# A change to a kernel

A Trainium2 kernel in raw Bass for eight cores. Each change is traced through the code before it is run; then its result is given, and at the end why.

## The inputs

From the reference program:

~~~python
D_MODEL = 1024
BATCH = 1
SEQ = 1024
DEPTH = 1
N_HEADS_A = 16
N_KV_A = 2
HEAD_DIM_A = 64
GROUP_A = N_HEADS_A // N_KV_A
CMP_BLOCK = 32
CMP_STRIDE = 16
CMP_HIDDEN = 128
SEL_BLOCK = 64
SEL_TOPK = 16
WINDOW = 512
Q_BLOCK = 128
N_HEADS_R = 4
KEY_DIM_R = 128
VAL_DIM_R = 256
RET_CHUNK = 128
D_FF = ((8 * D_MODEL + 767) // 768) * 256
ROPE_THETA = 10000.0
EPS = 1e-6
NEG = -1e30
BIG = 1e9
W_Q_A = N_HEADS_A * HEAD_DIM_A
W_KV_A = 3 * 2 * N_KV_A * HEAD_DIM_A
W_G_A = 3 * N_HEADS_A
W_Q_R = N_HEADS_R * KEY_DIM_R
W_K_R = N_HEADS_R * KEY_DIM_R
W_V_R = N_HEADS_R * VAL_DIM_R
W_G_R = N_HEADS_R * VAL_DIM_R
W_MERGE = 2 * D_MODEL
IN_WIDTHS = (W_Q_A, W_KV_A, W_G_A, W_Q_R, W_K_R, W_V_R, W_G_R, W_MERGE)
IN_SPLITS = tuple(int(v) for v in np.cumsum(IN_WIDTHS)[:-1])
N_IN = sum(IN_WIDTHS)
kernel_name = "nsa_retention_gated_hybrid_block"
_drawn_inputs = setup_inputs
def setup_inputs(seed: int = 0) -> dict:
    key = jax.random.key(seed)
    ks = jax.random.split(key, 20)
    f32 = jnp.float32
    L = DEPTH
    nrm = lambda k, shape, s: jax.random.normal(k, shape, f32) * s
    gain = lambda k: 1.0 + 0.1 * jax.random.normal(k, (L, D_MODEL), f32)
    cmp_in = CMP_BLOCK * HEAD_DIM_A
    return {
        "x": jax.random.normal(ks[0], (BATCH, SEQ, D_MODEL), f32),
        "g_pre_mix": gain(ks[1]),
        "w_in": nrm(ks[2], (L, D_MODEL, N_IN), D_MODEL ** -0.5),
        "cmp_pos_k": nrm(ks[3], (L, CMP_BLOCK, HEAD_DIM_A), 0.1),
        "cmp_w1_k": nrm(ks[4], (L, cmp_in, CMP_HIDDEN), cmp_in ** -0.5),
        "cmp_w2_k": nrm(ks[5], (L, CMP_HIDDEN, HEAD_DIM_A), CMP_HIDDEN ** -0.5),
        "cmp_pos_v": nrm(ks[6], (L, CMP_BLOCK, HEAD_DIM_A), 0.1),
        "cmp_w1_v": nrm(ks[7], (L, cmp_in, CMP_HIDDEN), cmp_in ** -0.5),
        "cmp_w2_v": nrm(ks[8], (L, CMP_HIDDEN, HEAD_DIM_A), CMP_HIDDEN ** -0.5),
        "w_branch_a": nrm(ks[9], (L, N_HEADS_A * HEAD_DIM_A, D_MODEL), (N_HEADS_A * HEAD_DIM_A) ** -0.5),
        "w_branch_b": nrm(ks[10], (L, N_HEADS_R * VAL_DIM_R, D_MODEL), (N_HEADS_R * VAL_DIM_R) ** -0.5),
        "w_out": nrm(ks[11], (L, D_MODEL, D_MODEL), D_MODEL ** -0.5),
        "g_post_mix": gain(ks[12]),
        "g_pre_ffn": gain(ks[13]),
        "w_ffn_gate": nrm(ks[14], (L, D_MODEL, D_FF), D_MODEL ** -0.5),
        "w_ffn_up": nrm(ks[15], (L, D_MODEL, D_FF), D_MODEL ** -0.5),
        "w_ffn_down": nrm(ks[16], (L, D_FF, D_MODEL), D_FF ** -0.5),
        "g_post_ffn": gain(ks[17]),
    }
def setup_inputs(seed=0):
    import zlib
    import numpy as np
    out = dict(_drawn_inputs(seed))
    spreads = {}
    factors = {'cmp_pos_k': 8.0}
    for name, (base, spread) in spreads.items():
        noise = np.random.default_rng([zlib.crc32(name.encode()), seed]).standard_normal(out[name].shape)
        drawn = base * np.exp(spread * noise) if base else spread * noise
        out[name] = __import__('jax').numpy.asarray(drawn.astype(out[name].dtype))
    for name, factor in factors.items():
        out[name] = (out[name] * factor).astype(out[name].dtype)
    return out
~~~

## The kernel

This version passes the check below. Parts that the changes do not touch are left out, as marked.

~~~python
from contextlib import ExitStack
import concourse.bass as bass
from concourse import mybir
F32 = mybir.dt.float32
FR = mybir.dt.float32r
ALU = mybir.AluOpType
ACT = mybir.ActivationFunctionType
AX = mybir.AxisListType
P = 128
CORES = 8
S = 1024
D = 1024
KC = D // P
CH = S // P
OWN = CH - 1
WIN0 = OWN - 4
NWIN = CH - WIN0
# ... lines 18 to 20 left out
HEADS = 16
NCMP = 63
CPITCH = NCMP + 3
RH = 4
DV = 256
FF = 2816
FCH = FF // 256
EPS = 1e-6
ATT_SCALE = DH ** -0.5
PV_GROUPS = 2 * HEADS
BLOCK = 2048
B_KV, B_KR, B_KW, B_QA, B_GATE, B_QR, B_VR, B_FILL = 0, 2, 4, 5, 9, 10, 12, 16
FILLERS = ("gate",) * 2 + ("merge",) * 4 + ("b",) * 2
N_FILL, FIRST_B = len(FILLERS), FILLERS.index("b")
B_WA = B_FILL + 2 * N_FILL
B_WO, B_FFN = B_WA + 4, B_WA + 8
GATE_UP = [(B_FFN, B_FFN + 2), (B_FFN + 1, B_FFN + 3), (B_FFN + 4, B_FFN + 5)]
GATE_UP += [(B_FFN + 6 + 3 * j, B_FFN + 7 + 3 * j) for j in range(FCH - 3)]
DOWN = [B_FFN + 8 + 3 * j for j in range(FCH - 3)] + [B_FFN + 3 * FCH - 3 + j for j in range(3)]
NB = B_FFN + 3 * FCH
B_W1 = NB
ATT_SPLITS = range(B_FILL + 4, B_WA + 3)
POOL_SPLITS = [B_FILL + 1, B_FILL + 2, B_FILL + 3, *ATT_SPLITS]
WHOLE = (B_WO, B_WO + 1)
# ... lines 45 to 59 stand in the diff
N_MASK = 2 * P + DH
C_W2K, C_W2V = C_MASK + N_MASK, C_MASK + N_MASK + P
C_POS = C_W2V + DH
C_ROPEA, C_ROPER = C_POS + 32, C_POS + 32 + 96
C_DEC = C_ROPER + 192
N_CONST = C_DEC + RH * P
def layer(nc, xt_d, x_d, w_d, const_d, rope_d, pad_d, gain_d, out_d):
    with ExitStack() as ctx:
        def sem(name):
            return ctx.enter_context(nc.semaphore(name))
        def tile(scope, name, shape, dt=F32):
            return scope.enter_context(nc.sbuf_tensor(name, [P, *shape], dt))
        def weight_slots(scope, name, n):
# ... lines 73 to 81 stand in the diff
        qscale = tile(ctx, "query_scale", [RH])
        aqscale = tile(ctx, "att_query_scale", [1])
        tot = tile(ctx, "row_stats", [16])
        bst, mv, lnv = tile(ctx, "ret_bn", [RH, 6]), tile(ctx, "ret_mean_var", [RH, 2]), tile(ctx, "ret_ln", [3, RH])
        ps = ctx.enter_context(nc.psum_tensor("ps", [P, 8, HALF], F32))
        ident = const[:, C_ID:C_ID + P]
        scb = ExitStack()
# ... lines 89 to 105 stand in the diff
        xr = tile(sc1, "x_rows", [2, D])
        xsh = tile(sc1, "x_rows_hi", [D], FR)
        xsl = tile(sc1, "x_rows_lo", [D], FR)
        kph = tile(sc1, "ret_k_hi", [2, RH * P], FR)
        kpl = tile(sc1, "ret_k_lo", [2, RH * P], FR)
        kev = tile(sc1, "ret_k_even", [RH * P])
        rt = tile(sc1, "rope_part", [RH * P])
        rope = tile(sc1, "rope_tables", [CH, 288])
        junk1 = tile(sc1, "x_squares", [D])
        sc1.close()
        sc2 = ExitStack()
        sc2a = ExitStack()
        w1 = [tile(sc2a, f"cmp_w1_{c}", [BLOCK]) for c in "kv"]
        sc2a.close()
        mlog = tile(sc2, "merge_gates", [2 * D])
        pth = [tile(sc2, "probs_T_hi_even", [2, HALF], FR)]
        ret = tile(sc2, "ret_y", [RH, DV])
        kk = tile(sc2, "sel_k_hi_twice", [KV, S], FR)
        kkw = tile(sc2, "win_cmp_k_hi_twice", [KV, NWIN * P + DH], FR)
        klo = tile(sc2, "sel_k_lo_pad", [KV, S], FR)
        klw = tile(sc2, "win_cmp_k_lo_pad", [KV, NWIN * P + DH], FR)
        kch, kcl = kkw[:, :, NWIN * P:], klw[:, :, NWIN * P:]
        maskr = tile(sc2, "masks_r", [N_MASK], FR)
        identr = tile(sc2, "ident_r", [P], FR)
        gates = tile(sc2, "gates", [3 * HEADS])
        sc2b = ExitStack()
        kcs = tile(sc2b, "cmp_in_k", [KV, 16 * CPITCH])
        vcs = tile(sc2b, "cmp_in_v", [KV, 16 * CPITCH])
        qrow = tile(sc2b, "q_rows", [D])
        qt = tile(sc2b, "q_rope_part", [HALF])
        qrr = tile(sc2b, "ret_q_rows", [RH * P])
        GH = tile(sc2b, "ret_state_pre_hi", [KC, P], FR)
        GL = tile(sc2b, "ret_state_pre_lo", [KC, P], FR)
# ... lines 139 to 145 left out
        sc2b.close()
        sc3 = ExitStack()
        q2 = tile(sc3, "q_hi_lo", [HEADS, P], FR)
        Ps = tile(sc3, "probs_sel", [3, S])
        ya, yb, yT = (tile(sc3, n, [P]) for n in ("att_y_near", "att_y_far", "att_y_T"))
        q1 = tile(sc3, "q_hi_one", [4, P], FR)
        Pw = tile(sc3, "probs_win_cmp", [3, NWIN * P + DH])
        pth.append(tile(sc3, "probs_T_hi_odd", [2, HALF], FR))
# ... lines 154 to 166 stand in the diff
        glog = tile(scg, "ret_gate", [D])
        scg.close()
# ... lines 169 to 179 stand in the diff
        sc4a.close()
        sg = tile(sc4, "silu_gate", [2, 256])
        hd = tile(sc4, "ffn_hidden", [2, 256])
        hth = tile(sc4, "ffn_hidden_T_hi", [2, 256], FR)
        htl = tile(sc4, "ffn_hidden_T_lo", [2, 256], FR)
        xown = tile(sc4, "x_own", [D])
        xg = tile(sc4, "x_own_gained", [D])
# ... lines 187 to 192 stand in the diff
        first_loaded, first_hi, first_lo = sem("first_half_loaded"), sem("first_half_hi"), sem("first_half_lo")
        def place_of(b):
            return FIRST.index(b) if b < len(FIRST) else b
        w1_loaded = [sem("cmp_w1_k_loaded"), sem("cmp_w1_v_loaded")]
        block_hi, block_hi_dve = sem("block_hi"), sem("block_hi_dve")
        block_lo, block_lo_pool = sem("block_lo"), sem("block_lo_pool")
        multiplied = sem("blocks_multiplied")
        gains_loaded, consts_loaded, rope_loaded = sem("gains_loaded"), sem("consts_loaded"), sem("rope_loaded")
        pads_loaded, late_loaded = sem("pads_loaded"), sem("late_rows_loaded")
        mid_loaded, end_loaded = sem("post_mix_gain_loaded"), sem("post_ffn_gain_loaded")
        block = ctx.enter_context(nc.Block())
# ... lines 204 to 210 stand in the diff
        def n_mult(b):
            return b - 4
        def load_sp(sp, b):
            before = earlier(b)
            if before is not None and before < 5:
# ... lines 216 to 237 stand in the diff
            if b in DVE_HI:
                engine.wait_ge(block_hi_dve, DVE_HI.index(b) + 1)
            else:
                engine.wait_ge(block_hi, sum(e not in DVE_HI and e not in WHOLE for e in range(place_of(b) + 1)))
        def split_pool(pool, b):
            wait_hi(pool, b)
            hi, lo = split_of(b)
            nc.gpsimd.tensor_tensor(lo, raw_of(b), hi.bitcast(F32), ALU.subtract).then_inc(block_lo_pool, 1)
        def half_split_pool(pool, b, half):
            if half == 0:
                wait_hi(pool, b)
            at = slice(half * BLOCK // 2, (half + 1) * BLOCK // 2)
            hi, lo = split_of(b)
            done = nc.gpsimd.tensor_tensor(lo[:, at], raw_of(b)[:, at], hi[:, at].bitcast(F32), ALU.subtract)
            if half == 1:
                done.then_inc(block_lo_pool, 1)
        def wait_split(pe, b):
            if b in POOL_SPLITS:
                pe.wait_ge(block_lo_pool, POOL_SPLITS.index(b) + 1)
            else:
                pe.wait_ge(block_lo, sum(e not in POOL_SPLITS and e not in WHOLE for e in range(place_of(b) + 1)))
        def split_dve(dve, b):
            wait_hi(dve, b)
            hi, lo = split_of(b)
            nc.vector.tensor_tensor(lo, raw_of(b), hi.bitcast(F32), ALU.subtract).then_inc(block_lo, 1)
        def matmul3(out, xh_, xl_, wh_, wl_, first, last):
            nc.tensor.matmul(out, xh_, wh_, start=first, stop=False)
            nc.tensor.matmul(out, xl_, wh_, start=False, stop=False)
            return nc.tensor.matmul(out, xh_, wl_, start=False, stop=last)
        def project_pe(pe, out, xh, xl, b, n, per, k0=0, k1=KC, wait=True, count=True):
            for k in range(k0, k1):
# ... lines 269 to 271 left out
                elif wait and r == 0:
                    wait_split(pe, blk)
                hi, lo = split_of(blk)
                at = slice(r * n, (r + 1) * n)
                mm = matmul3(out, xh[:, k, :], xl[:, k, :], hi[:, at], lo[:, at], k == 0, k == KC - 1)
                if count and r == per - 1:
                    mm.then_inc(multiplied, 1)
# ... lines 279 to 291 left out
        XH, XL = x_of(OWN)
# ... lines 293 to 341 left out
        def x_sq_act(act, c):
# ... lines 343 to 345 left out
            nc.scalar.activation(junk1[:], xr[:, c % 2, :], ACT.Square, accum_out=ss[:, c:c + 1]).then_inc(x_sq, 1)
        def x_rms_act(act, c):
            act.wait_ge(x_ms, c + 1)
            nc.scalar.activation(rms[:, c:c + 1], ms[:, c:c + 1], ACT.Sqrt).then_inc(x_rms, 1)
# ... lines 350 to 365 left out
        def keys_out_act(act, c):
# ... lines 367 to 370 left out
            for h in range(RH):
                at = slice(h * P, (h + 1) * P)
                nc.scalar.activation(key_rows(c)[:, at], ps[:, 3 + c % 2, at], ACT.Copy,
                                     scale=kscale[:, c, h:h + 1]).then_inc(kr_out, 1)
        def stage1_act(act):
# ... lines 376 to 380 left out
            nc.scalar.activation(split_of(b)[0][:, 0:BLOCK // 2], raw_of(b)[:, 0:BLOCK // 2], ACT.Copy).then_inc(first_hi, 1)
            x_hi_act(act, 1, first=True)
            act.wait_ge(raw_loaded[SLOT[b]], 16)
            nc.scalar.activation(split_of(b)[0][:, BLOCK // 2:], raw_of(b)[:, BLOCK // 2:], ACT.Copy).then_inc(block_hi, 1)
# ... lines 385 to 398 left out
            for c in range(1, CH):
# ... lines 400 to 407 left out
                if c >= WIN0:
                    act.wait_ge(kw_done, c - WIN0 + 1)
                    nc.scalar.activation(wrows[:, :, c - WIN0, :], ps[:, 2, 0:2 * P].rearrange("p (a n) -> p a n", a=2), ACT.Copy,
                                         scale=rstd[:, c:c + 1]).then_inc(kw_out, 1)
# ... lines 412 to 421 left out
        def x_mean_dve(dve, c):
            col = slice(c, c + 1)
            dve.wait_ge(x_sq, c + 1)
            nc.vector.tensor_scalar(ms[:, col], ss[:, col], 1.0 / D, EPS, ALU.mult, ALU.add).then_inc(x_ms, 1)
        def x_scale_dve(dve, c):
            col = slice(c, c + 1)
            dve.wait_ge(x_rms, c + 1)
            nc.vector.reciprocal(rstd[:, col], rms[:, col]).then_inc(x_rstd, 1)
# ... lines 430 to 434 left out
            else:
                nc.vector.tensor_scalar(kscale[:, c, :], decay, rstd[:, col], None, ALU.mult).then_inc(x_ks, 1)
                nc.vector.tensor_scalar(aqscale[:], rstd[:, col], ATT_SCALE, None, ALU.mult).then_inc(aq_scale, 1)
        def state_dve(dve, c):
            for f in range(KC):
# ... lines 440 to 442 left out
                if c == 0:
                    nc.vector.tensor_scalar(G[:, f, :], ps[:, 5 + i % 3, :], g, None, ALU.mult).then_inc(g_added, 1)
                else:
                    dve.wait_ge(g_added, i - KC + 1)
                    nc.vector.scalar_tensor_tensor(out=G[:, f, :], in0=ps[:, 5 + i % 3, :], scalar=g, in1=G[:, f, :],
                                                   op0=ALU.mult, op1=ALU.add).then_inc(g_added, 1)
# ... lines 449 to 454 left out
        def stage1_dve(dve):
            def first_block(at, hi_done, lo_done):
                dve.wait_ge(hi_done, 1)
                raw, (hi, lo) = raw_of(FIRST[0]), split_of(FIRST[0])
                nc.vector.tensor_tensor(lo[:, at], raw[:, at], hi[:, at].bitcast(F32), ALU.subtract).then_inc(lo_done, 1)
# ... lines 460 to 487 left out
        def rope_pool(pool, x, part, table, heads, half, done):
# ... lines 489 to 493 left out
            tt(p4[:, :, 0, :], x4[:, :, 1, :], of(2), ALU.mult).then_inc(rope_step, 1)
            tt(p4[:, :, 1, :], x4[:, :, 0, :], of(1), ALU.mult).then_inc(rope_step, 1)
# ... lines 496 to 499 left out
            tt(x3, x3, cos, ALU.mult).then_inc(rope_step, 1)
            steps[0] += 1
            pool.wait_ge(rope_step, steps[0])
            tt(x, x, part, ALU.add).then_inc(done, 1)
        def x_gain_pool(pool, c, first=False):
# ... lines 505 to 510 left out
            nc.gpsimd.tensor_tensor(xt[:, c % 2, k], xt[:, c % 2, k], g, ALU.mult).then_inc(x_gain, 1)
# ... lines 512 to 540 left out
        def stage1_sp(sp):
            def x_turned(c, k, loaded):
                sp.dma_start(xt[:, c % 2, k], xt_d[c, :, k.start * P:k.stop * P].rearrange("p (k n) -> p k n", n=P)).then_inc(loaded, 16)
            def x_rows(c):
                sp.dma_start(xr[:, c % 2, :], x_d[c * P:(c + 1) * P, :]).then_inc(xr_loaded[c % 2], 16)
            sp.dma_start(const[:, 0:C_ID], const_d[:, 0:C_ID]).then_inc(gains_loaded, 16)
            b = FIRST[0]
            for c in range(2):
                at = slice(c * BLOCK // 2, (c + 1) * BLOCK // 2)
                x_turned(c, x_part(c, True), x_first_loaded[c])
                sp.dma_start(raw_of(b)[:, at], w_d[b, :, at]).then_inc(raw_loaded[SLOT[b]] if c else first_loaded, 16)
# ... lines 552 to 558 left out
            sp.dma_start(rope[:], rope_d).then_inc(rope_loaded, 16)
            sp.dma_start(const[:, C_ID:], const_d[:, C_ID:]).then_inc(consts_loaded, 16)
            for c in range(2, CH):
                sp.wait_ge(x_lo, x_n(c - 2))
                x_turned(c, x_part(c, False), xt_loaded[c % 2])
                sp.wait_ge(xs_lo, c - 1)
# ... lines 565 to 596 left out
        def values_pe(pe, h):
            if h == 0:
                pe.wait_ge(kr_out, RH * CH)
# ... lines 600 to 648 left out
        def stage2_pe(pe):
# ... lines 650 to 668 left out
            pe.wait_ge(kr_roped, CH)
# ... lines 670 to 703 left out
        def turned_keys_act(act, i):
            hi, _, at, w = turned_keys(i)
# ... lines 706 to 710 left out
        def turned_keys_dve(dve, i):
            hi, lo, at, w = turned_keys(i)
# ... lines 713 to 730 left out
        def state_split_act(act, h):
            if h >= 1:
                act.wait_ge(multiplied, n_mult(B_VR + h - 1))
# ... lines 734 to 739 left out
        def value_out_act(act, h):
            act.wait_ge(multiplied, n_mult(B_VR + h))
            if h >= 2:
                act.wait_ge(o_done, h - 1)
            nc.scalar.activation(vo[:, h % 2, :], ps[:, vr_bank(h), 0:DV], ACT.Copy, scale=rs_own).then_inc(vo_out, 1)
# ... lines 745 to 756 left out
        def stage2_act(act):
# ... lines 758 to 762 left out
            act.wait_ge(multiplied, n_mult(B_QA + 1))
            act.wait_ge(aq_scale, 1)
            nc.scalar.activation(qrow[:, 0:HALF], ps[:, 0, :], ACT.Copy, scale=aqscale[:]).then_inc(qa_out, 1)
            split_act(act, B_QR)
            act.wait_ge(multiplied, n_mult(B_QA + 3))
            nc.scalar.activation(qrow[:, HALF:D], ps[:, 1, :], ACT.Copy, scale=aqscale[:]).then_inc(qa_out, 1)
# ... lines 769 to 773 left out
            act.wait_ge(multiplied, n_mult(B_GATE))
            nc.scalar.activation(gates[:], ps[:, 2, 0:48], ACT.Copy, scale=rs_own).then_inc(gate_out, 1)
            state_split_act(act, 0)
            act.wait_ge(multiplied, n_mult(B_QR + 1))
            act.wait_ge(q_scale, 1)
            for h in range(RH):
                at = slice(h * P, (h + 1) * P)
                nc.scalar.activation(qrr[:, at], ps[:, 3, at], ACT.Copy, scale=qscale[:, h:h + 1]).then_inc(qr_out, 1)
# ... lines 782 to 793 left out
            nc.scalar.activation(qdT[:, 0:256], ps[:, t_bank(T_Q), 0:256], ACT.Copy).then_inc(t_act, 1)
            turned_q_act(act, 0)
            split_act(act, B_VR + 3)
            turned_q_act(act, 1)
            value_out_act(act, 2)
# ... lines 799 to 805 stand in the diff
            nc.scalar.activation(kch[:, :, 0:NCMP], ps[:, CMP_BANK, 0:KV * NCMP].rearrange("p (v n) -> p v n", v=KV), ACT.Copy)\
                .then_inc(cmp_out, 1)
            nc.scalar.activation(vC[0:NCMP, :, 0:DH], ps[0:NCMP, CMP_BANK, 256:256 + P].rearrange("p (v n) -> p v n", v=KV),
                                 ACT.Copy).then_inc(cmp_out, 1)
            o_out_act(act, 0)
            o_out_act(act, 1)
            split_act(act, B_FILL + 2)
# ... lines 813 to 816 left out
            split_act(act, B_FILL + 3)
# ... lines 818 to 841 left out
        def stage2_dve(dve):
# ... lines 843 to 847 left out
            for t, x in enumerate((kcs, vcs)):
                pos = const[:, C_POS + 16 * t:C_POS + 16 * (t + 1)].rearrange("p (n r) -> p r n", n=2)
                for v in range(KV):
                    spare = x[0:64, v, :].rearrange("p (r e n) -> p r e n", e=2, n=CPITCH)[:, :, :, NCMP + 1:]
                    for e in range(2):
                        done = nc.vector.tensor_copy(spare[:, :, e, :], pos[64 * e:64 * e + 64])
# ... lines 854 to 857 left out
            dve.wait_ge(kr_roped, CH)
            nc.vector.tensor_scalar(qscale[:], const[:, C_DQ:C_DQ + RH], rs_own, None, ALU.mult).then_inc(q_scale, 1)
# ... lines 860 to 883 left out
            nc.vector.tensor_tensor(im[:], ps[:, INNER_BANK, :], const[:, C_DEC:C_DEC + RH * P], ALU.mult).then_inc(im_out, 1)
# ... lines 885 to 889 left out
            state_out_dve(dve, 2)
            state_split_dve(dve, 3)
            split_dve(dve, B_FILL)
            dve.wait_ge(cmp_mlp, 2)
# ... lines 894 to 907 stand in the diff
                                    kch[0:64, :, 0:NCMP].bitcast(F32), ALU.subtract).then_inc(cmp_lo, 1)
            nc.vector.tensor_tensor(vC[0:NCMP, :, DH:P], ps[0:NCMP, CMP_BANK, 256:256 + P].rearrange("p (v n) -> p v n", v=KV),
                                    vC[0:NCMP, :, 0:DH].bitcast(F32), ALU.subtract).then_inc(cmp_lo, 1)
            state_out_dve(dve, 3)
# ... lines 912 to 919 left out
        def norm_stats_dve(dve):
# ... lines 921 to 924 left out
            nc.vector.tensor_scalar(lnv[:, 0, :], mv[:, :, 1], EPS, None, ALU.add).then_inc(ln_ve, 1)
        def norm_dve(dve, h):
            if h == 0:
                dve.wait_ge(ln_std, 1)
                nc.vector.reciprocal(lnv[:, 2, :], lnv[:, 1, :]).then_inc(ln_rs, 1)
                dve.wait_ge(ln_rs, 1)
            nc.vector.tensor_scalar(ret[:, h, :], ret[:, h, :], mv[:, h, 0:1], lnv[:, 2, h:h + 1],
                                    ALU.subtract, ALU.mult).then_inc(ret_ln, 1)
        def norm_pool(pool):
# ... lines 934 to 936 left out
            nc.gpsimd.tensor_tensor(flat, flat, glog[:], ALU.mult).then_inc(r_y, 1)
        def stage2_pool(pool):
# ... lines 939 to 950 left out
            rope_pool(pool, qrow[:, HALF:D], qt[:], const[:, C_ROPEA:C_ROPEA + 96], 8, 32, q_roped)
# ... lines 952 to 961 left out
            for n, (x, v) in enumerate(((vs[:], vS), (wrows[:, 1], vW))):
# ... lines 963 to 965 left out
                nc.gpsimd.tensor_tensor(v[:, :, :, DH:P], x, v[:, :, :, 0:DH].bitcast(F32), ALU.subtract).then_inc(v_lo, 1)
        tq_done, q_hi, q_lo, q_set = sem("q_turned"), sem("q_hi"), sem("q_lo"), sem("q_rows_set")
        att_s, att_nm, att_exp = sem("att_scores"), sem("att_neg_max"), sem("att_exp")
        att_c, att_w, att_p = sem("att_weight_steps"), sem("att_weights"), sem("att_probs_weighted")
        att_t, pt_hi, pt_lo = sem("att_turned"), sem("probs_T_hi"), sem("probs_T_lo")
# ... lines 971 to 977 stand in the diff
        GROUPS = [[("sel", kb) for kb in range(4)], [("sel", kb) for kb in range(4, 8)],
                  [("win", kb) for kb in range(4)], [("win", 4), ("cmp", 5)]]
        STEPS = 4 * HEADS
        O_BANK, F_BANK, T_BANK = 6, 7, 4
# ... lines 982 to 989 left out
        for s_ in range(STEPS):
# ... lines 991 to 993 left out
            FILL_TO.append(last_ if taken_ or s_ == 0 else
# ... lines 995 to 997 left out
        SPLIT_AT = {b: BLOCK_AT[b - 4 - B_FILL] + 4 + (b == B_FILL + 5) for b in ATT_SPLITS}
# ... lines 999 to 1001 left out
        def scores_pe(pe, p, part):
            kv = p * KV // HEADS
# ... lines 1004 to 1009 left out
            edge, diag, last = maskr[:, 0:P], maskr[:, P:2 * P], maskr[:, P:N_MASK]
# ... lines 1011 to 1017 left out
            else:
                keys(ps[:, 2, :], kkw[:, kv, 0:HALF], klw[:, kv, 0:HALF], [(0, P, edge)])
                keys(ps[:, 3, 0:P + DH], kkw[:, kv, HALF:], klw[:, kv, HALF:], [(0, P + DH, last)]).then_inc(att_s, 1)
# ... lines 1021 to 1032 left out
        def pv_pe(pe, u):
# ... lines 1034 to 1047 left out
            mm.then_inc(pv_done, 1)
        def fill_pe(pe, m0, m1):
            for m in range(m0, m1):
# ... lines 1051 to 1057 left out
                hi, lo = turned[0] if FILLERS[j] == "b" else (XH, XL)
# ... lines 1059 to 1069 left out
        def stage3_pe(pe):
            pe.wait_ge(o_out, RH)
            pe.wait_ge(v_lo, 2)
# ... lines 1073 to 1082 left out
        def probs_act(act, s):
# ... lines 1084 to 1086 left out
            if u >= 2:
                act.wait_ge(pv_done, u - 1)
            if g == 3:
                if s >= 8:
                    act.wait_ge(y_sum, 2 * (s // 8) - 1)
                nc.scalar.activation(wsel[:, s % 2, :], ps[:, T_BANK + s % 2, 2 * P:3 * P], ACT.Copy).then_inc(w_sel, 1)
# ... lines 1093 to 1101 left out
        def exp_act(act, p, part):
            def exp(kind, out, src):
                b = BR[kind]
                nc.scalar.activation(out, src, ACT.Exp, bias=nm[:, p % 2, b:b + 1],
                                     accum_out=ls[:, p % 2, b:b + 1]).then_inc(att_exp, 1)
# ... lines 1107 to 1109 left out
            if p >= 2:
                act.wait_ge(att_w, 3 * (p - 2) + (1 if part == 0 else 3))
# ... lines 1112 to 1116 left out
        def fill_act(act, j):
            act.wait_ge(multiplied, n_mult(B_FILL + 2 * j + 1))
            if FILLERS[j] == "b":
                dst, scale = ret[:].rearrange("p h e -> p (h e)"), 1.0
            else:
                dst, scale = (glog if FILLERS[j] == "gate" else mlog)[:], rs_own
            at = j - FILLERS.index(FILLERS[j])
            nc.scalar.activation(dst[:, at * HALF:(at + 1) * HALF], ps[:, F_BANK, :], ACT.Copy, scale=scale).then_inc(fill_out, 1)
# ... lines 1125 to 1127 left out
        def pair_sum_dve(dve, pair):
            dve.wait_ge(pv_done, 4 * pair + 4)
# ... lines 1130 to 1141 left out
        def pair_add(engine, ops, pair):
            engine.wait_ge(y_sum, 2 * pair + 2)
            if pair >= 1:
                engine.wait_ge(y_hi, pair)
                engine.wait_ge(att_y, pair)
            ops.tensor_tensor(yT[:], ya[:], yb[:], ALU.add).then_inc(y_T, 1)
        def pair_lo(engine, ops, pair):
            engine.wait_ge(y_hi, pair + 1)
            hi, lo = turned[1]
            ops.tensor_tensor(lo[:, pair, :], yT[:], hi[:, pair, :].bitcast(F32), ALU.subtract).then_inc(att_y, 1)
        def stage3_act(act):
            for s in range(STEPS):
# ... lines 1154 to 1161 left out
                if s == NORM_AT:
                    act.wait_ge(ln_ve, 1)
                    nc.scalar.activation(lnv[:, 1, :], lnv[:, 0, :], ACT.Sqrt).then_inc(ln_std, 1)
# ... lines 1165 to 1185 left out
        def weights_dve(dve, p, part):
            i = p % 2
            branches = (1,) if part == 0 else (2, 0)
            for n, b in enumerate(branches):
                dve.wait_ge(att_exp, 3 * p + 1 + part + n)
                nc.vector.reciprocal(li[:, i, b:b + 1], ls[:, i, b:b + 1]).then_inc(att_c, 1)
            if p >= 4:
                dve.wait_ge(att_t, turned_by(p - 4, 1))
            for n, b in enumerate(branches):
                dve.wait_ge(att_c, 3 * p + 1 + part + n)
                nc.vector.tensor_scalar(rg[:, p % 4, b:b + 1], li[:, i, b:b + 1], 1e30, gates[:, 3 * p + b:3 * p + b + 1],
                                        ALU.min, ALU.mult).then_inc(att_w, 1)
        def weigh_pool(pool, p):
            pool.wait_ge(att_w, 3 * p + 3)
# ... lines 1200 to 1204 left out
        def stage3_pool(pool):
# ... lines 1206 to 1209 left out
            for s in range(STEPS):
                if s % 4 == 1 and s // 4 + 4 < HEADS:
# ... lines 1212 to 1223 left out
        def stage3_dve(dve):
# ... lines 1225 to 1244 left out
            pair_sum_dve(dve, HEADS // 2 - 1)
            pair_add(dve, nc.vector, HEADS // 2 - 1)
            pair_lo(dve, nc.vector, HEADS // 2 - 1)
        tr, tr_hi, tr_lo = sem("rows_turned"), sem("rows_T_hi"), sem("rows_T_lo")
        m_sig, b_out, a_out, mixed = sem("merge_sigmoid"), sem("branch_b_out"), sem("branch_a_out"), sem("mixed")
# ... lines 1250 to 1256 stand in the diff
        ROW_BANKS = (F_BANK, F_BANK, 0, 1, 0, 1)
        def rows_pe(pe, i, src):
            if i >= 1:
                pe.wait_ge(tr_lo, i if i < 3 else i - 1)
            for j in range(4):
# ... lines 1262 to 1268 left out
        TURNED = {"mix": (0, 1), "h": (1, 3)}
        def turned_of(i):
            hi, lo = turned[1 if i >= 4 else 0]
            at = (slice(None), slice(4 * (i % 2), 4 * (i % 2) + 4), slice(None))
            return hi[at], lo[at], ps[:, ROW_BANKS[i], :].rearrange("p (k n) -> p k n", k=4)
        def rows_act(act, i):
            hi, _, bank = turned_of(i)
            act.wait_ge(tr, i + 1)
            nc.scalar.activation(mixT[:] if i == 2 else hi, bank, ACT.Copy).then_inc(tr_hi, 1)
        def rows_dve(dve, i):
            hi, lo, bank = turned_of(i)
            dve.wait_ge(tr_hi, i + 1)
            nc.vector.tensor_tensor(lo, bank, hi.bitcast(F32), ALU.subtract).then_inc(tr_lo, 1)
        def rows_project_pe(pe, which, b, bank, half, k0=0, k1=4):
            if which == "att":
                pe.wait_ge(att_y, HEADS // 4 * (half + 1))
                hi, lo = turned[1]
            else:
                pe.wait_ge(tr_lo, TURNED[which][1] + half + 1)
                hi, lo = turned[TURNED[which][0]]
            project_pe(pe, ps[:, bank, :], hi, lo, b - half, HALF, 4, 4 * half + k0, 4 * half + k1)
        def mix_whole_pe(pe, b, bank):
            pe.wait_ge(tr_hi, 3)
            pe.wait_ge(raw_loaded[SLOT[b]], 16 * SLOT_USE[b])
# ... lines 1293 to 1295 left out
            mm.then_inc(multiplied, 1)
# ... lines 1297 to 1300 left out
        def ffn_down_pe(pe, j):
# ... lines 1302 to 1306 left out
            hi, lo = split_of(b)
# ... lines 1308 to 1314 left out
            mm.then_inc(multiplied, 1)
# ... lines 1316 to 1322 left out
        def stage4_pe(pe):
# ... lines 1324 to 1326 left out
            pe.wait_ge(att_exp, 3 * HEADS)
            pv_pe(pe, PV_GROUPS - 1)
            rows_project_pe(pe, "att", B_WA, 4, 0)
            rows_project_pe(pe, "att", B_WA + 1, 5, 0)
            rows_project_pe(pe, "att", B_WA + 2, 4, 1)
            rows_project_pe(pe, "att", B_WA + 3, 5, 1, 0, 3)
            turn_rows(2, mixed, mix)
            rows_project_pe(pe, "att", B_WA + 3, 5, 1, 3, 4)
            mix_whole_pe(pe, B_WO, 6)
            turn_rows(3, mixed, mix)
            mix_whole_pe(pe, B_WO + 1, 7)
            rows_project_pe(pe, "mix", B_WO + 2, 6, 1)
            rows_project_pe(pe, "mix", B_WO + 3, 7, 1)
            turn_rows(4, h_row, h2)
            rows_project_pe(pe, "h", B_FFN, gate_up_bank(0), 0)
            turn_rows(5, h_row, h2)
            rows_project_pe(pe, "h", B_FFN + 1, gate_up_bank(1), 0)
            rows_project_pe(pe, "h", B_FFN + 2, gate_up_bank(0), 1)
            rows_project_pe(pe, "h", B_FFN + 3, gate_up_bank(1), 1)
            for j in range(2, FCH):
                if j >= 3:
                    pe.wait_ge(f_hid, j - 2)
                for half in range(2):
                    rows_project_pe(pe, "h", GATE_UP[j][half], gate_up_bank(j), half)
# ... lines 1351 to 1353 left out
            for j in (FCH - 2, FCH - 1):
                ffn_turn_pe(pe, j)
                ffn_down_pe(pe, j - 1)
            ffn_down_pe(pe, FCH - 1)
        def sq_act(act, src, col, junk, done):
            nc.scalar.activation(junk, src, ACT.Square, accum_out=tot[:, col:col + 1]).then_inc(done, 1)
        def sqrt_ready_act(act):
# ... lines 1361 to 1367 stand in the diff
                for b in blocks:
                    split_act(act, b)
            pair_hi_act(act, HEADS // 2 - 1)
            splits(range(ATT_SPLITS.stop, B_WO))
            sqrt_ready_act(act)
            rows_act(act, 2)
            splits(range(B_WO + 2, B_FFN))
            rows_act(act, 3)
            splits(range(B_FFN, B_FFN + 2))
            for g in range(2):
                act.wait_ge(multiplied, n_mult(B_WO + 2 + g))
                sq_act(act, ps[:, 6 + g, :], g, junk4[:, g * HALF:(g + 1) * HALF], o_sq)
            root_act(act, 0, o_sq, o_ms, o_rms)
            split_act(act, B_FFN + 2)
            rows_act(act, 4)
            splits(range(B_FFN + 3, B_FFN + 5))
# ... lines 1384 to 1398 stand in the diff
                if j >= 2:
                    hidden_hi_act(act, j - 2)
            splits(range(NB - 2, NB))
            hidden_hi_act(act, FCH - 2)
            hidden_hi_act(act, FCH - 1)
            sqrt_ready_act(act)
            for g in range(2):
                act.wait_ge(*((first_out, 1) if g == 0 else (multiplied, n_mult(DOWN[-1]))))
                sq_act(act, ps[:, 6 + g, :], 10 + g, h2[:, g * HALF:(g + 1) * HALF], e_sq)
            root_act(act, 10, e_sq, e_ms, e_rms)
        def root_act(act, c, sq, m, r):
            act.wait_ge(m, 1)
            act.wait_ge(sq, 2)
            nc.scalar.activation(tot[:, c + 4:c + 5], tot[:, c + 1:c + 2], ACT.Sqrt, bias=tot[:, c + 3:c + 4], scale=1.0 / D)\
                .then_inc(r, 1)
        def hidden_hi_act(act, j):
            act.wait_ge(f_t, j + 1)
            if j >= 2:
                act.wait_ge(multiplied, n_mult(DOWN[j - 2]))
# ... lines 1418 to 1422 left out
        def half_mean_dve(dve, c, sq, m):
            dve.wait_ge(sq, 1)
            nc.vector.tensor_scalar(tot[:, c + 3:c + 4], tot[:, c:c + 1], 1.0 / D, EPS, ALU.mult, ALU.add).then_inc(m, 1)
        def rows_rstd_dve(dve, c, r, rs):
            dve.wait_ge(r, 1)
            nc.vector.reciprocal(tot[:, c + 5:c + 6], tot[:, c + 4:c + 5]).then_inc(rs, 1)
            dve.wait_ge(rs, 1)
        def stage4_dve(dve):
# ... lines 1431 to 1436 left out
            splits(range(ATT_SPLITS.stop, B_WO))
            dve.wait_ge(m_sig, 1)
            for g in range(2):
                dve.wait_ge(multiplied, n_mult(B_WA + 2 + g))
                nc.vector.tensor_tensor(ps[:, 4 + g, :], ps[:, 4 + g, :], mlog[:, half(g)], ALU.mult).then_inc(a_out, 1)
                dve.wait_ge(a_out, g + 1)
                dve.wait_ge(b_out, 1)
                nc.vector.tensor_tensor(mix[:, half(g)], ps[:, 4 + g, :], tb[:, half(g)], ALU.add).then_inc(mixed, 1)
            split_dve(dve, B_WO + 2)
            rows_dve(dve, 3)
            splits((B_WO + 3, B_FFN))
            half_mean_dve(dve, 0, o_sq, o_ms)
            dve.wait_ge(x_gained, 2)
            nc.vector.tensor_tensor(ps[:, 4, :], ps[:, 6, :], gain[:, 1, half(0)], ALU.mult).then_inc(o_gain, 1)
            rows_rstd_dve(dve, 0, o_rms, o_rs)
            dve.wait_ge(o_gain, 1)
            nc.vector.scalar_tensor_tensor(out=h2[:, half(0)], in0=ps[:, 4, :], scalar=tot[:, 5:6],
                                           in1=xg[:, half(0)], op0=ALU.mult, op1=ALU.add).then_inc(h_row, 1)
            nc.vector.scalar_tensor_tensor(out=ps[:, 5, :], in0=ps[:, 7, :], scalar=tot[:, 5:6],
                                           in1=gain[:, 1, half(1)], op0=ALU.mult, op1=ALU.mult).then_inc(o_nrm, 1)
            rows_dve(dve, 4)
            dve.wait_ge(o_nrm, 1)
            nc.vector.tensor_tensor(h2[:, half(1)], ps[:, 5, :], xg[:, half(1)], ALU.add).then_inc(h_row, 1)
            splits((B_FFN + 1, B_FFN + 2))
            for g in range(2):
                nc.vector.scalar_tensor_tensor(out=x2[:, half(g)], in0=ps[:, 6 + g, :], scalar=tot[:, 5:6],
                                               in1=gain[:, 0, half(g)], op0=ALU.mult, op1=ALU.mult).then_inc(o_nrm, 1)
            for g in range(2):
                dve.wait_ge(o_nrm, g + 2)
# ... lines 1466 to 1477 stand in the diff
                if j >= 2:
                    dve.wait_ge(f_t, j - 1)
                nc.vector.scalar_tensor_tensor(out=hd[:, j % 2, :], in0=ps[:, gate_up_bank(j), 256:512], scalar=tot[:, 9:10],
                                               in1=sg[:, j % 2, :], op0=ALU.mult, op1=ALU.mult).then_inc(f_hid, 1)
                if j >= 2:
                    hidden_lo_dve(dve, j - 2)
            for j in (FCH - 2, FCH - 1):
                split_dve(dve, NB - FCH + j)
                hidden_lo_dve(dve, j)
            for g in range(2):
# ... lines 1488 to 1491 left out
                nc.vector.tensor_tensor(y[:, half(g)], ps[:, 6 + g, :], gain[:, 2, half(g)], ALU.mult).then_inc(e_gain, 1)
            rows_rstd_dve(dve, 10, e_rms, e_rs)
            for g in range(2):
                dve.wait_ge(e_gain, g + 1)
                nc.vector.scalar_tensor_tensor(out=y[:, half(g)], in0=y[:, half(g)], scalar=tot[:, 15:16],
                                               in1=x2[:, half(g)], op0=ALU.mult, op1=ALU.add).then_inc(e_y, 1)
        def stage4_pool(pool):
            pool.wait_ge(m_sig, 1)
            pool.wait_ge(pv_done, PV_GROUPS)
            nc.gpsimd.tensor_tensor(tb[:], ret[:].rearrange("p h e -> p (h e)"), mlog[:, D:2 * D], ALU.mult).then_inc(b_out, 1)
            pool.dma_start(gain[:, 1, :], gain_d[:, 1, :]).then_inc(late_loaded, 16)
            pool.dma_start(xown[:], x_d[OWN * P:S, :]).then_inc(late_loaded, 16)
            pool.dma_start(gain[:, 0, :], gain_d[:, 0, :]).then_inc(mid_loaded, 16)
            pool.wait_ge(late_loaded, 32)
            nc.gpsimd.tensor_tensor(xg[:], xown[:], gain[:, 1, :], ALU.mult).then_inc(x_gained, 1)
            pool.wait_ge(x_gained, 1)
            pool.wait_ge(mid_loaded, 16)
            nc.gpsimd.tensor_tensor(gain[:, 1, :], gain[:, 1, :], gain[:, 0, :], ALU.mult).then_inc(x_gained, 1)
            pool.dma_start(gain[:, 2, :], gain_d[:, 2, :]).then_inc(end_loaded, 16)
        @block.sync
        def _(sp):
            stage1_sp(sp)
            for b in range(6, B_FILL):
                if b in (13, 15):
                    sp.wait_ge(multiplied, n_mult(B_QA))
# ... lines 1517 to 1523 stand in the diff
                sp.dma_start(out_d[:, g * HALF:(g + 1) * HALF], y[:, g * HALF:(g + 1) * HALF]).then_inc(stored, 16)
            sp.wait_ge(stored, 32)
        @block.gpsimd
        def _(pool):
# ... lines 1528 to 1532 left out
        def _(pe):
# ... lines 1534 to 1538 left out
        def _(act):
# ... lines 1540 to 1544 left out
        def _(dve):
# ... lines 1546 to 1549 left out
def kernel(**inputs):
# ... lines 1551 to 1559 left out
    def blocks_of(w, per):
        n = w.shape[1]
        b = w.reshape(-1, per, P, n).transpose(0, 2, 1, 3).reshape(-1, P, per * n)
        return [np.pad(v, ((0, 0), (0, BLOCK - per * n))) for v in b]
# ... lines 1564 to 1567 left out
    kc, vc, ks, vs, kw, vw = (wkv[:, i * P:(i + 1) * P] for i in range(6))
# ... lines 1569 to 1616 left out
    for core in range(CORES):
# ... lines 1618 to 1640 left out
    args = [nc.dram_tensor(n, v.shape, F32, kind="ExternalInput").ap() for n, v in maps[0].items()]
    args.append(nc.dram_tensor("out", (P, D), F32, kind="ExternalOutput").ap())
# ... lines 1643 to 1645 left out
~~~

## The check

Each version is built for the chip and then run in the instruction-level simulator with its race detector on. The run must end, and the outputs must be finite and agree with the reference within bounds. A version can fail by a data race, a semaphore race, a deadlock, NaN or inf, wrong values, a read of memory that it has not written, or a refusal by the build. The simulator fills memory that was never written with NaN and refuses most reads of bytes that still belong to an earlier tile. The race detector takes semaphore waits and drains, with what follows from them, as order. Queue order serves between TensorE's matmuls and transposes, except in the row-tile case below; on another engine it does not order a compute instruction's write after an earlier compute instruction's read, whatever the distance. It also counts as data races, when nothing orders them, two engines on one PSUM bank and 32-partition quadrant, reads included; two matmuls from different row tiles of one tiling mode into one bank and quadrant; and two Pool instructions in which different Q7 cores both read or both write the same 16 partitions, the cores being counted from each operand's start partition. A wait on an engine's compute instruction covers its earlier compute instructions. Most reads of SBUF or PSUM bytes last written under another tensor's name are refused, padding included.

## Change 1, to the kernel above

~~~diff
--- before.py
+++ after.py
@@ -45,15 +45,27 @@
 FIRST = [B_KR, B_KR + 1, B_KV, B_KV + 1]
 BLOCK_WIDTH = {b: KC * 48 if b == B_GATE else BLOCK for b in range(NB)}
 DVE_HI = list(ATT_SPLITS)[1::2]
-JOIN = {B_WO: 6, B_WO + 1: 7, B_WO + 2: 8}
+JOIN = {B_FILL + 2: 6, B_FILL + 5: 7, B_WO: 8, B_WO + 1: 9, B_WO + 2: 10, B_WO + 3: 11, B_FFN: 12}
 SLOT, _round = list(range(6)), [0, 1, 2, 3]
 for _b in range(6, NB):
     SLOT.append(JOIN[_b] if _b in JOIN else _round.pop(0))
     _round.append(SLOT[-1])
 SLOT_USE = [SLOT[:b + 1].count(SLOT[b]) for b in range(NB)]
+HI_JOIN = {B_FFN + 1: 6, B_FFN + 2: 7, B_FFN + 3: 8}
+HI_SLOT, _round = list(range(6)), [0, 1, 2, 3]
+for _b in range(6, NB):
+    if _b == B_FILL:
+        _round.remove(3)
+    if _b in WHOLE:
+        HI_SLOT.append(None)
+        continue
+    HI_SLOT.append(HI_JOIN[_b] if _b in HI_JOIN else _round.pop(0))
+    _round.append(HI_SLOT[-1])
 def earlier(b):
     found = [e for e in range(b) if SLOT[e] == SLOT[b]]
     return found[-1] if found else None
+def last_hi(slot, b):
+    return [e for e in range(b) if HI_SLOT[e] == slot][-1]
 C_GT, C_DK, C_DQ, C_VALID = 0, KC, KC + 4 * CH, KC + 4 * CH + 4
 C_ID = 48
 C_MASK = C_ID + P
@@ -73,9 +85,13 @@
             place = ExitStack()
             raw = tile(place, f"w_raw_{name}", [n, BLOCK])
             place.close()
-            return [(raw[:, i, :], lo[:, i, :], hi[:, i, :]) for lo in [tile(scope, f"w_lo_{name}", [n, BLOCK], FR)]
-                    for hi in [tile(scope, f"w_hi_{name}", [n, BLOCK], FR)] for i in range(n)]
-        slots = weight_slots(ctx, "ring", 4)
+            lo = tile(scope, f"w_lo_{name}", [n, BLOCK], FR)
+            return [(raw[:, i, :], lo[:, i, :]) for i in range(n)]
+        def hi_slots(scope, name, n):
+            hi = tile(scope, f"w_hi_{name}", [n, BLOCK], FR)
+            return [hi[:, i, :] for i in range(n)]
+        ring = weight_slots(ctx, "ring", 5)
+        his = hi_slots(ctx, "ring", 3) + [ring[4][1]]
         const = tile(ctx, "const_table", [N_CONST])
         ss, ms, rms, rstd = (tile(ctx, n, [CH]) for n in ("sum_sq", "mean_sq", "rms", "rstd"))
         kscale = tile(ctx, "key_scale", [CH, RH])
@@ -89,17 +105,15 @@
         G = tile(scb, "ret_state_pre", [KC, RH * P])
         xh1 = tile(scb, "x_T_hi_odd", [KC, P], FR)
         xl1 = tile(scb, "x_T_lo_odd", [KC, P], FR)
-        sck = ExitStack()
-        wsel, ysum = tile(sck, "sel_weight_T", [2, P]), tile(sck, "att_y_parts", [2 * P])
-        sck.close()
-        kodd = tile(scb, "ret_k_odd", [RH * P])
-        vs = tile(scb, "sel_v_rows", [CH, P])
         scv = ExitStack()
+        kodd = tile(scv, "ret_k_odd", [RH * P])
         vcr = tile(scv, "cmp_v_rows", [CH, P])
         rows = tile(scv, "k_rows", [CH, 2 * P])
         wrows = tile(scv, "win_kv_rows", [2, NWIN, P])
+        vs = tile(scv, "sel_v_rows", [CH, P])
         sc1 = ExitStack()
-        slots += weight_slots(sc1, "more", 2)
+        slots = ring[:4] + weight_slots(sc1, "more", 2)
+        his += hi_slots(sc1, "more", 2)
         xh0 = tile(sc1, "x_T_hi_even", [KC, P], FR)
         xl0 = tile(sc1, "x_T_lo_even", [KC, P], FR)
         xt = tile(sc1, "x_T_raw", [2, KC, P])
@@ -154,13 +168,16 @@
         ptl = [tile(sc3, f"probs_T_lo_{i}", [2, HALF], FR) for i in ("even", "odd")]
         nm, ls, li = (tile(sc3, n, [2, 3]) for n in ("neg_max", "row_sum", "row_sum_inv"))
         rg = tile(sc3, "row_weight", [4, 3])
+        wsel = tile(sc3, "sel_weight_T", [2, P])
         sc3.close()
         sc2.close()
         scv.close()
         sco = ExitStack()
+        ysum = tile(sco, "att_y_parts", [2 * P])
         vS = tile(sco, "sel_v_hi_lo", [CH, KV, P], FR)
         vW = tile(sco, "win_v_hi_lo", [NWIN, KV, P], FR)
         vC = tile(sco, "cmp_v_hi_lo", [KV, P], FR)
+        slots += [ring[4]] + weight_slots(sco, "spare", 1)
         sco.close()
         scb.close()
         scg = ExitStack()
@@ -169,11 +186,12 @@
         sc4 = ExitStack()
         turned = [(tile(sc4, f"rows_T_hi{i}", [KC, P], FR), tile(sc4, f"rows_T_lo{i}", [KC, P], FR)) for i in range(2)]
         slots += weight_slots(sc4, "late", 1)
-        gain = tile(sc4, "gain_rows", [3, D])
+        his += hi_slots(sc4, "late", 1)
         mixT = tile(sc4, "mix_T", [4, P])
-        tile(sc4, "left_free", [256])
-        tile(sc4, "gates_and_branches_in_place", [4 * D])
-        slots += weight_slots(sc4, "last", 2)
+        tile(sc4, "left_free", [1280])
+        tile(sc4, "w_spare_in_place", [BLOCK])
+        his += hi_slots(sc4, "gates_and_branches", 2)
+        slots += weight_slots(sc4, "last", 4)
         sc4a = ExitStack()
         tb = tile(sc4a, "branch_b_gated", [D])
         mix = tile(sc4a, "mix", [D])
@@ -187,6 +205,7 @@
         x2 = tile(sc4, "x_mid", [D])
         h2 = tile(sc4, "x_mid_gained", [D])
         y = tile(sc4, "out_rows", [D])
+        gain = tile(sc4, "gain_rows", [3, D])
         junk4 = y
         sc4.close()
         raw_loaded = [sem(f"raw_loaded{i}") for i in range(len(slots))]
@@ -204,7 +223,7 @@
         def raw_of(b):
             return slots[SLOT[b]][0][:, 0:BLOCK_WIDTH[b]]
         def split_of(b):
-            _, lo, hi = slots[SLOT[b]]
+            lo, hi = slots[SLOT[b]][1], his[HI_SLOT[b]]
             return hi[:, 0:BLOCK_WIDTH[b]], lo[:, 0:BLOCK_WIDTH[b]]
         kv_done, kr_done, kw_done = sem("kv_done"), sem("kr_done"), sem("kw_done")
         cmp_mlp, pv_done = sem("cmp_mlp"), sem("att_pv_done")
@@ -216,22 +235,38 @@
                 sp.wait_ge(*((kv_done, CH) if before < B_KR else (kr_done, CH)))
             elif before is not None:
                 sp.wait_ge(multiplied, n_mult(before))
-            if b == B_WO:
+            if b == B_FILL + 2:
+                sp.wait_ge(multiplied, n_mult(last_hi(3, B_FILL)))
+            elif b == B_FILL + 5:
+                sp.wait_ge(v_lo, 2)
+            elif b == B_WO:
                 sp.wait_ge(multiplied, n_mult(B_FILL + 2 * FIRST_B - 1))
             elif b in JOIN:
                 sp.wait_ge(att_s, 2 * HEADS)
+                if b == B_FFN:
+                    sp.wait_ge(att_w, 3 * HEADS)
             sp.dma_start(raw_of(b), w_d[b, :, 0:BLOCK_WIDTH[b]]).then_inc(raw_loaded[SLOT[b]], 16)
+        def wait_hi_free(engine, b):
+            if b == B_FFN + 1:
+                engine.wait_ge(pv_done, PV_GROUPS)
+            elif b in HI_JOIN:
+                engine.wait_ge(mixed, 2)
+            elif b >= B_FILL:
+                engine.wait_ge(multiplied, n_mult(last_hi(HI_SLOT[b], b)))
         def split_act(act, b):
+            wait_hi_free(act, b)
             act.wait_ge(raw_loaded[SLOT[b]], 16 * SLOT_USE[b])
             nc.scalar.activation(split_of(b)[0], raw_of(b), ACT.Copy).then_inc(block_hi, 1)
         def half_split_act(act, b, half):
             if half == 0:
+                wait_hi_free(act, b)
                 act.wait_ge(raw_loaded[SLOT[b]], 16 * SLOT_USE[b])
             at = slice(half * BLOCK // 2, (half + 1) * BLOCK // 2)
             done = nc.scalar.activation(split_of(b)[0][:, at], raw_of(b)[:, at], ACT.Copy)
             if half == 1:
                 done.then_inc(block_hi, 1)
         def hi_dve(dve, b):
+            wait_hi_free(dve, b)
             dve.wait_ge(raw_loaded[SLOT[b]], 16 * SLOT_USE[b])
             nc.vector.tensor_copy(split_of(b)[0], raw_of(b)).then_inc(block_hi_dve, 1)
         def wait_hi(engine, b):
@@ -799,7 +834,7 @@
             state_split_act(act, 3)
             split_act(act, B_FILL)
             hidden_act(act, 1)
-            nc.scalar.activation(gates[:], gates[:], ACT.Exp, scale=-1.0).then_inc(g_exp, 1)
+            nc.scalar.activation(gates[:], gates[:], ACT.Exp, scale=-1.0).then_inc(gate_steps, 1)
             split_act(act, B_FILL + 1)
             act.wait_ge(cmp_kv, 1)
             act.wait_ge(c2_set, 6)
@@ -894,14 +929,14 @@
             nc.vector.memset(q1[64:128].bitcast(F32), 0.0).then_inc(q_zero, 1)
             dve.wait_ge(q_zero, 1)
             nc.vector.memset(q1[64:65].bitcast(F32), 1.0).then_inc(q_one, 1)
-            dve.wait_ge(g_exp, 1)
-            nc.vector.tensor_scalar(gates[:], gates[:], 1.0, None, ALU.add).then_inc(g_one, 1)
-            dve.wait_ge(g_one, 1)
-            nc.vector.reciprocal(gates[:], gates[:]).then_inc(g_inv, 1)
-            dve.wait_ge(g_inv, 1)
+            dve.wait_ge(gate_steps, 1)
+            nc.vector.tensor_scalar(gates[:], gates[:], 1.0, None, ALU.add).then_inc(gate_steps, 1)
+            dve.wait_ge(gate_steps, 2)
+            nc.vector.reciprocal(gates[:], gates[:]).then_inc(gate_steps, 1)
+            dve.wait_ge(gate_steps, 3)
             nc.vector.tensor_scalar(gates[:, 0:48:3], gates[:, 0:48:3], const[:, C_VALID:C_VALID + 1], None, ALU.mult)\
-                .then_inc(g_ok, 1)
-            dve.wait_ge(g_ok, 1)
+                .then_inc(gate_steps, 1)
+            dve.wait_ge(gate_steps, 4)
             dve.wait_ge(cmp_out, 2)
             dve.wait_ge(pads_set, 3)
             nc.vector.tensor_tensor(kcl[0:64, :, 0:NCMP], ps[0:64, CMP_BANK, 0:KV * NCMP].rearrange("p (v n) -> p v n", v=KV),
@@ -971,7 +1006,7 @@
         w_sel, y_sum = sem("sel_weight_T"), sem("att_y_parts")
         y_T, y_hi, att_y = sem("att_y_T"), sem("att_y_T_hi"), sem("att_y_T_lo")
         v_hi, v_lo = sem("v_hi"), sem("v_lo")
-        g_exp, g_one, g_inv, g_ok = sem("gate_exp"), sem("gate_one"), sem("gate_sigmoid"), sem("gate_valid")
+        gate_steps = sem("gate_exp_one_sigmoid_valid")
         fill_out, r_silu, r_y = sem("fill_out"), sem("ret_silu"), sem("ret_y_done")
         q_zero, q_one = sem("q_zeros_set"), sem("q_ones_set")
         BR = {"cmp": 0, "sel": 1, "win": 2}
@@ -1250,7 +1285,7 @@
         o_sq, o_ms, o_rms, o_rs = sem("o_sq"), sem("o_ms"), sem("o_rms"), sem("o_rstd")
         o_gain, o_nrm, x_mid, h_row = sem("o_gained"), sem("o_normed"), sem("x_mid_done"), sem("h_rows")
         sqrt_ready, x_gained = sem("sqrt_ready"), sem("x_own_gained")
-        h_sq, h_ms, h_rms, h_rs = sem("h_sq"), sem("h_ms"), sem("h_rms"), sem("h_rstd")
+        h_steps = sem("x_mid_sq_ms_rms_rstd")
         f_silu, f_hid, f_t, f_hi, f_lo = sem("f_silu"), sem("f_hidden"), sem("f_turned"), sem("f_hi"), sem("f_lo")
         e_sq, e_ms, e_rms, e_rs = sem("e_sq"), sem("e_ms"), sem("e_rms"), sem("e_rstd")
         first_out, e_gain, e_y, stored = sem("first_half_out"), sem("e_gained"), sem("e_y"), sem("out_stored")
@@ -1361,7 +1396,7 @@
             nc.scalar.activation(tot[:, 15:16], const[:, C_VALID:C_VALID + 1], ACT.Sqrt).then_inc(sqrt_ready, 1)
         def ffn_splits(j):
             def until(i):
-                return min(GATE_UP[i][1] + 5, NB - 3) if i < FCH - 1 else NB - 2
+                return min(GATE_UP[i][1] + 4, NB - 3) if i < FCH - 1 else NB - 2
             return range(until(j - 1) if j else B_FFN + 6, until(j))
         def stage4_act(act):
             def splits(blocks):
@@ -1384,15 +1419,15 @@
             rows_act(act, 5)
             act.wait_ge(x_mid, 2)
             act.wait_ge(o_sq, 2)
-            nc.scalar.activation(junk4[:], x2[:], ACT.Square, accum_out=tot[:, 6:7]).then_inc(h_sq, 1)
-            act.wait_ge(h_ms, 1)
-            nc.scalar.activation(tot[:, 8:9], tot[:, 7:8], ACT.Sqrt).then_inc(h_rms, 1)
+            nc.scalar.activation(junk4[:], x2[:], ACT.Square, accum_out=tot[:, 6:7]).then_inc(h_steps, 1)
+            act.wait_ge(h_steps, 2)
+            nc.scalar.activation(tot[:, 8:9], tot[:, 7:8], ACT.Sqrt).then_inc(h_steps, 1)
             split_act(act, B_FFN + 5)
             for j in range(FCH):
                 splits(ffn_splits(j))
                 act.wait_ge(multiplied, n_mult(GATE_UP[j][1]))
                 if j == 0:
-                    act.wait_ge(h_rs, 1)
+                    act.wait_ge(h_steps, 4)
                 if j >= 2:
                     act.wait_ge(f_hid, j - 1)
                 nc.scalar.activation(sg[:, j % 2, :], ps[:, gate_up_bank(j), 0:256], ACT.Silu, scale=tot[:, 9:10]).then_inc(f_silu, 1)
@@ -1466,12 +1501,12 @@
                 nc.vector.tensor_tensor(x2[:, half(g)], x2[:, half(g)], xown[:, half(g)], ALU.add).then_inc(x_mid, 1)
             rows_dve(dve, 5)
             split_dve(dve, B_FFN + 3)
-            dve.wait_ge(h_sq, 1)
-            nc.vector.tensor_scalar(tot[:, 7:8], tot[:, 6:7], 1.0 / D, EPS, ALU.mult, ALU.add).then_inc(h_ms, 1)
-            dve.wait_ge(h_rms, 1)
-            nc.vector.reciprocal(tot[:, 9:10], tot[:, 8:9]).then_inc(h_rs, 1)
+            dve.wait_ge(h_steps, 1)
+            nc.vector.tensor_scalar(tot[:, 7:8], tot[:, 6:7], 1.0 / D, EPS, ALU.mult, ALU.add).then_inc(h_steps, 1)
+            dve.wait_ge(h_steps, 3)
+            nc.vector.reciprocal(tot[:, 9:10], tot[:, 8:9]).then_inc(h_steps, 1)
             splits(range(B_FFN + 4, B_FFN + 6))
-            dve.wait_ge(h_rs, 1)
+            dve.wait_ge(h_steps, 4)
             for j in range(FCH):
                 splits(ffn_splits(j))
                 dve.wait_ge(f_silu, j + 1)
@@ -1517,7 +1552,7 @@
                     t = (b - 13) // 2
                     sp.dma_start(w1[t][:], w_d[B_W1 + t]).then_inc(w1_loaded[t], 16)
                 load_sp(sp, b)
-            for b in (*range(B_FILL, B_WA), B_WO, *range(B_WA, B_WA + 3), B_WO + 1, B_WO + 2, B_WA + 3, *range(B_WO + 3, NB)):
+            for b in (*range(B_FILL, B_WA + 1), B_WO, *range(B_WA + 1, B_WO), *range(B_WO + 1, NB)):
                 load_sp(sp, b)
             for g in range(2):
                 sp.wait_ge(e_y, g + 1)
~~~

### Trace

1. Hunks in order.
   - Tables: `JOIN` gets seven entries; new `HI_JOIN`, `HI_SLOT`, `last_hi`.
   - Weight memory: five raw/lo ring slots and three hi buffers, the fourth hi being `ring[4][1]`.
   - Scopes: `kodd` and `vs` move into `scv`, `wsel` into `sc3`, `ysum` into `sco`; a spare slot is added.
   - sc4: one late hi, two hi over gates and branches, four last slots; `gain` moves to the end.
   - `split_of`, `load_sp`, and the new `wait_hi_free` in the three hi writers.
   - Gate semaphores merge into `gate_steps`, h semaphores into `h_steps`.
   - `ffn_splits` goes from +5 to +4; SP load order changes.

2. Constants: B_FILL=16, B_WA=32, B_WO=36, B_FFN=40, NB=73.
   Raw slots: 16→2, 17→3, 18→6, 19→0, 20→1, 21→7, 22→2, 23→3, 24→6, 30→6, 35→3; 36 to 40→8 to 12; 41→6, 42→0.
   The list has ring 0-3, more 4-5, ring[4] 6, spare 7, late 8, last 9-12: 13 entries, matching.
   Hi slots: 12→2, 13→3, 14→0, 15→1. At 16 slot 3 is removed, leaving [2,0,1]; 16→2, 17→0, 18→1, 19→2, then period three to 35→0. Then 38→1, 39→2, 40→0, 41→6, 42→7, 43→8, then period six. The list has 3+1+2+1+2=9 entries. Indices are in range.

3. Does raw 18 destroy a live hi? Slot 6 is `ring[4]`, whose lo held hi slot 3. `last_hi(3, B_FILL)` is 13, so SP waits for `multiplied` >= 9. PE has then consumed block 13. The DMA writes `w_raw_ring` before that name is read; closed.

4. Layout in fp32 words from the scb base. G 0-4096, xh1/xl1 to 6144, kodd to 6656, vcr to 7680, rows to 9728, wrows to 11008, vs to 12032. sc2: mlog 12032-14080, pth0 to 15104, ret to 16128, kk to 18176, kkw to 19584, klo to 21632, klw to 23040, maskr to 23360, identr to 23488, gates to 23536. sc3: q2 to 25584, Ps to 28656, ya/yb/yT to 29040, q1 to 29552, Pw to 31664, pth1 to 32688, ptl to 34736, small tiles to 34776, wsel to 35032.
   sco: ysum 6144-6400, vS to 8448, vW to 9728, vC to 9984, spare to 12032, ending exactly before mlog.
   Does spare hit vs or wrows too early? Block 21's load waits for `v_lo` 2, and the v_lo loop is the Pool's read of `vs[:]` and `wrows[:, 1]`. Those reads are covered. Earlier PE reads of wrows keys, and of kodd before vS, are in lines left out.

5. sc4: turned 0-4096, late raw/lo 4096-6144, late hi to 8192, mixT to 8704, left_free to 9984, the spare placeholder to 12032, two hi to 16128, last four to 24320.
   - Block 36 overwrites xh1/xl1 after `multiplied` covers block 27, the last gate/merge block. Block 32's load stands before it and needs only block 26. Closed.
   - Hi 41 lies over ysum and vS. `pv_done` 32 frees vS. For ysum, ACT has already run `pair_hi_act` of the last pair, behind y_T, behind y_sum. Closed.
   - Hi 42 covers mlog, hi 43 covers pth0 and ret. `mixed` 2 follows DVE's mlog reads and `b_out`, which is Pool's ret read. Closed.
   - Blocks 37-39 cover kk, kkw, klo and klw after all 32 `att_s`. Block 40 covers 22272-24320: masks, identr, gates and part of q2. `att_w` 48 adds DVE's last gates read. Printed use of maskr is in `scores_pe`; identr's uses are left out.

6. `gain` now lies at 31488-34560, over Pw, pth1 and ptl, below wsel. Its DMAs follow `pool.wait_ge(pv_done, PV_GROUPS)`, so PE has consumed those tiles. x2, h2 and y keep their offsets, 24320 still being the end of last. Closed.

7. Space. Ring 16384 words = 65536 B. Const 1520 words = 6080 B; small tiles 576 B. From scb, 35032 words = 140128 B. Sum 212320 B against about 208 KiB usable, per the Trainium skill's SBUF page.

8. Merged semaphores. `gate_steps`: ACT gives 1, DVE waits 1 and gives 2, waits 2 and gives 3, waits 3 and gives 4, waits 4. `h_steps`: ACT 1, DVE 2, ACT waits 2 and gives 3, DVE waits 3 and gives 4; ACT and DVE wait 4. Each increment is behind the previous value, so no wait has two meanings.

9. Are hi buffers reused before PE is done, or is a wait unreachable? Block 16 waits for 12, 17 for 14, 18 for 15: all stage-2 blocks. Block 19 uses hi 2, so ACT waits for `multiplied` >= 12, which is block 16, the first filler. `stage3_pe` opens with `o_out` 4 and `v_lo` 2. Does ACT still owe those after `split_act(act, B_FILL + 3)`? Lines 813-816 and 818-841 are left out, as is the place where PE first fills (670-703). No printed line forms a cycle; the risk stays open.

10. Attention phase: `SPLIT_AT` is `BLOCK_AT[b-4-B_FILL] + 4`, while the hi now waits for b-3. Block 20 waits for 17, 27 for 24, 34 for 31. Sixteen blocks over 64 steps average four steps each, so b-3 falls at about the split step. A much wider gap could block ACT, but the table lines are left out. The lo subtraction reads hi before PE multiplies, so the wait also covers that reader.

11. Stage 4. Block 35 waits for 32, 38 for 33, 39 for 34, 40 for 35; PE reaches each without the new split. FFN: `until(0)`=46, so j=0 is empty; j=1 gives 46 (waits 40); j=2 gives 47 and 48 (wait 41, 42); j=3 gives 49 and 50 (wait 43, 44); j=10 gives 69 and 70 (wait 63, 64); 71 and 72 wait for 65 and 66. GATE_UP[10] is (67,68), so each awaited block precedes what ACT waits for next. ACT and DVE share the range. No cycle.

12. Forecast: data orders close and the memory fits with 672 B spare. The riskiest new access is hi 43 over ret and pth0, closed by `engine.wait_ge(mixed, 2)`. The only possible fault left is a hang at block 19 or a filler split, resting on unprinted lines. A pass is the likelier result.

Verdict before the run: it passes the check (chance of passing: 62 in 100).

### Result

The version passed the check. It also gave the right result on a Trainium2 chip.

## Why change 1 passed

A near version failed with a data race:

~~~text
RaceCondition: Single-core race (core 0)
WRITE(w_raw_last) without proper synchronization with prior op READ(gates) which is DVE instruction #415, but this WRITE is only synchronized with DVE instructions through #411. The current op is SDMA packets on HWDGE queue of SP (qSPDynamicHW) engines 0,1,2,3,4,5,6,7,8,9,10,11,12,13,14,15 (#64 on engine 0).
[cut]
~~~

From that version to this one:

~~~diff
--- before.py
+++ after.py
@@ -244,4 +244,6 @@
             elif b in JOIN:
                 sp.wait_ge(att_s, 2 * HEADS)
+                if b == B_FFN:
+                    sp.wait_ge(att_w, 3 * HEADS)
             sp.dma_start(raw_of(b), w_d[b, :, 0:BLOCK_WIDTH[b]]).then_inc(raw_loaded[SLOT[b]], 16)
         def wait_hi_free(engine, b):
~~~

The place most likely to break is the raw load of block 40, `B_FFN`, now in slot 12, the last quarter of `w_raw_last`. In words from the scb base it fills 22272 to 24320, and `gates` lies at 23488 to 23536, inside it.

`sp.wait_ge(att_s, 2 * HEADS)` orders the DMA after the last attention scores on PE. DVE reads `gates` later than that, in `weights_dve`, once the exponentials of those scores are done.

The near version had only that wait. Its message names a WRITE(w_raw_last) from the SP queue against READ(gates) by DVE #415, with order known only through #411. The message does not name the source line of #415; it is likely a weight step of the last heads.

The added lines are `if b == B_FFN:` and `sp.wait_ge(att_w, 3 * HEADS)`. Each head adds 3 to `att_w`, so 48 needs all 16 heads, and every increment sits on the instruction that reads `gates`. The rule, from the stated check and the message, is that a DMA may overwrite bytes that a compute engine reads only behind a wait or an explicit drain that covers their last reader. The version with the wait passed in the simulator and gave the right result on a chip; the near version on a chip is not run.

The trace in hindsight. Step 5 decided it: it put block 40 over `gates` and closed that with "`att_w` 48 adds DVE's last gates read", which is the line the near version lacks. Step 12 named hi 43 as the riskiest access instead.

One false step, 5: "Blocks 37-39 cover kk, kkw, klo and klw". These blocks end at 22272 and klw runs from 21632 to 23040, so block 40 holds its last 768 words; `att_s` 32 guards that load too.

Steps 4, 5, 9 and 10 leaned on left-out lines, and step 10's "about the split step" was a guess. Step 10 also dropped the printed `+ (b == B_FILL + 5)`, which puts block 21's split one step later. The pass settles steps 9 and 10's doubt about a hang for this run. The 212320 B sum, slot tables and FFN ranges recount correctly.

To carry over. When a weight load is moved onto the bytes of earlier tiles, list every tile under each slot and its last reader on each engine: a wait on the score matmuls does not cover a later DVE read of another tile in the same slot.
